# A change to a kernel

A Trainium2 kernel in raw Bass. Each change is traced through the code before it is run; then its result is given, and at the end why.

## The inputs

From the reference program:

~~~python
D_MODEL = 1024
BATCH = 1
SEQ = 256
DEPTH = 2
D_MIX = D_MODEL
HEAD_DIM = 64
M_WIDTH = D_MIX // 2
M_HEAD_DIM = 128
M_HEADS = M_WIDTH // M_HEAD_DIM
M_CHUNK = 64
CONV_W = 4
B_WIDTH = D_MIX // 4
B_HEADS = B_WIDTH // HEAD_DIM
MOBA_BLOCK = 256
MOBA_TOPK = 3
N_WIDTH = D_MIX // 4
N_HEADS = N_WIDTH // HEAD_DIM
CMP_LEN = 32
CMP_STRIDE = 16
CMP_HIDDEN = 128
SEL_BLOCK = 64
SEL_TOPK = 16
WINDOW = 512
Q_BLOCK = 64
D_FF = 4 * D_MODEL
ROPE_THETA = 500000.0
ROT_DIM = HEAD_DIM // 4
NORM_EPS = 1e-6
NEG = -1e30
BIG = 1e9
SPLITS = ((M_WIDTH,) * 4 + (M_HEADS, M_HEADS)
          + (B_WIDTH,) * 3
          + (N_WIDTH,) + (HEAD_DIM,) * 6
          + (3 * N_HEADS,))
D_IN = sum(SPLITS)
SPLIT_POINTS = tuple(int(v) for v in np.cumsum(SPLITS)[:-1])
GRID_W = 64
CTX_LEN = 256
N_MIXERS = 2
N_HEADS_2 = 8
N_KV_HEADS = 2
HEAD_DIM_2 = D_MODEL // N_HEADS_2
KV_REP = N_HEADS_2 // N_KV_HEADS
QKV_DIM = (N_HEADS_2 + 2 * N_KV_HEADS) * HEAD_DIM_2
Q_BLOCK_2 = 128
N_MOD = 6
def setup_inputs(seed=0):
    out = dict(first_inputs(seed))
    for name, value in second_inputs(seed + 1).items():
        if name != "x":
            out[name + "_2"] = value
    return out
def setup_inputs(seed=0):
    import zlib
    import numpy as np
    out = dict(_drawn_inputs(seed))
    spreads = {}
    factors = {'m_norm': 5.06,
     'moba_qk_norm': 8.0,
     'nsa_q_norm': 8.0,
     'nsa_k_norm': 8.0,
     'cmp_pe': 8.0,
     'norm_mix': 3.067,
     'ctx_2': 4.45,
     'norm1_gain_2': 8.0,
     'norm2_gain_2': 8.0,
     'q_norm_gain_2': 8.0,
     'k_norm_gain_2': 8.0,
     'attn_sinks_2': 8.0}
    for name, (base, spread) in spreads.items():
        noise = np.random.default_rng([zlib.crc32(name.encode()), seed]).standard_normal(out[name].shape)
        drawn = base * np.exp(spread * noise) if base else spread * noise
        out[name] = __import__('jax').numpy.asarray(drawn.astype(out[name].dtype))
    for name, factor in factors.items():
        out[name] = (out[name] * factor).astype(out[name].dtype)
    return out
~~~

## The kernel

This version passes the check below. Parts that the changes do not touch are left out, as marked.

~~~python
from contextlib import ExitStack
import numpy as np
import concourse.bass as bass
from concourse import mybir
P = 128
F32 = mybir.dt.float32
U32 = mybir.dt.uint32
ALU = mybir.AluOpType
ACT = mybir.ActivationFunctionType
AX = mybir.AxisListType.X
D = 1024
KT = D // P
S = 256
NT = S // P
DEPTH = 2
# ... lines 16 to 18 left out
MW, MH, MD = 512, 4, 128
HD = 64
NG = 22
# ... lines 22 to 26 left out
NC_CMP = S // 16 - 1
CMP_H = 128
H2, KV2, HD2 = 8, 2, 128
# ... lines 30 to 35 stand in the diff
    parts = {}
    i = np.arange(P)
    parts["ident"] = np.eye(P)
# ... lines 39 to 49 left out
    half = HD2 // 2
# ... lines 51 to 59 left out
    sel = np.zeros((P, 4, P))
    for h in range(4):
        sel[h, h] = 1.0
# ... lines 63 to 65 left out
    at = 0
# ... lines 67 to 71 left out
class Lane:
    def __init__(self, sem):
        self.sem, self.n, self.steps, self.seen = sem, 0, [], {}
    def waits(self, after):
        need = {}
        todo = list(after)
        while todo:
            a = todo.pop()
            if a is None:
                continue
            if isinstance(a, list):
                todo += a
                continue
            sem, v = a
            key = id(sem)
            if self.seen.get(key, 0) < v and (key not in need or need[key][1] < v):
                need[key] = (sem, v)
        for key, (_, v) in need.items():
            self.seen[key] = v
        return list(need.values())
    def do(self, fn, *after):
        self.n += 1
        self.steps.append((fn, self.waits(after), self.sem, 1))
        return (self.sem, self.n)
    def dma(self, count, out, in_, *after, scattered=False):
        count.n += 16
        self.steps.append((lambda e: e.dma_start(out, in_, allow_slow_non_contiguous=scattered), self.waits(after), count.sem, 16))
        return (count.sem, count.n)
    def play(self, e):
        for fn, waits, sem, by in self.steps:
# ... lines 102 to 107 stand in the diff
class Turns:
    def __init__(self, bufs):
        self.bufs, self.free, self.i = bufs, [[] for _ in bufs], 0
    def take(self):
        i = self.i % len(self.bufs)
        self.i += 1
        free, self.free[i] = self.free[i], None
        assert free is not None, "a buffer is taken before its last reader is known"
        return i, self.bufs[i], free
    def done(self, i, *counts):
        self.free[i] = list(counts)
# ... lines 119 to 125 stand in the diff
    def sem(self):
        self.used += 1
        return self.sems[self.used - 1]
    def count(self):
        return Count(self.sem())
    def play_pool(self, e):
        self.pool.play(e)
        if self.soft:
            for c in self.soft:
                e.wait_ge(c.sem, c.n)
            e.dma_reset()
    def run(self):
        with self.nc.Block() as block:
            block.sync(lambda e: self.sp.play(e))
            block.scalar(lambda e: self.act.play(e))
            block.vector(lambda e: self.dve.play(e))
            block.gpsimd(self.play_pool)
            block.tensor(lambda e: self.pe.play(e))
        self.nc.all_engine_barrier(sems_to_clear=range(self.sems[0].num, self.sems[self.used - 1].num + 1))
class Stream:
    def __init__(self, st, ring, plan):
        self.st, self.ring, self.plan = st, ring, plan
        self.counts = [st.count() for _ in ring]
        self.short = st.count()
        if any(len(p) > 2 for p in plan):
            st.soft.append(self.short)
        self.loaded, self.asked, self.at = [], 0, 0
        for _ in ring:
            self.load()
    def load(self, *after):
        if self.asked < len(self.plan):
# ... lines 157 to 161 left out
            else:
                for j, src in enumerate(parts):
                    landed = self.st.pool.dma(self.short, dst[:, j], src, *after)
            self.loaded.append((dst, landed))
            self.asked += 1
    def take(self):
        self.at += 1
        return self.loaded[self.at - 1]
    def done(self, *counts):
        self.load(*counts)
def mm_group(pairs):
    def fn(e):
        last = None
        for out, terms in pairs:
# ... lines 176 to 181 stand in the diff
        last = None
# ... lines 183 to 188 stand in the diff
        return lambda e: e.tensor_scalar(out, a, s1, None, op0)
    return lambda e: e.tensor_scalar(out, a, s1, s2, op0, op1)
def tt(out, a, b, op):
    return lambda e: e.tensor_tensor(out, a, b, op)
def stt(out, a, s, b, op0, op1):
    return lambda e: e.scalar_tensor_tensor(out=out, in0=a, scalar=s, in1=b, op0=op0, op1=op1)
# ... lines 195 to 198 left out
def cp(out, a):
    return lambda e: e.tensor_copy(out, a)
def af(out, a, func, bias=None, scale=1.0, acc=None):
    def fn(e):
        kw = {} if acc is None else {"accum_out": acc}
        if bias is not None:
            kw["bias"] = bias
        return e.activation(out, a, func, scale=scale, **kw)
    return fn
def flat(ap, pattern, **kw):
    return ap.rearrange(pattern, **kw)
def wide(ap, shape, *axes):
    for a in axes:
# ... lines 212 to 221 stand in the diff
def sigmoid_of(st, out, a, *after):
    t = st.dve.do(ts(out, a, -EXP_MAX, None, ALU.max), *after)
    t = st.act.do(af(out, out, ACT.Exp, scale=-1.0), t)
    t = st.dve.do(ts(out, out, 1.0, None, ALU.add), t)
    return st.dve.do(lambda e: e.reciprocal(out, out), t)
def first_block(st, sb, A, C, x, ring, l):
    pe, dve, act, pool, sp = st.pe, st.dve, st.act, st.pool, st.sp
    at = lambda name: A[name][bass.DynSlice(l, 1)]
    ident = C("ident")
    chunk = lambda w, c0, n: (lambda slot: slot[:, 0:KT * n].rearrange("p (k n) -> p k n", k=KT),
# ... lines 232 to 234 left out
    plan = [chunk(w_in, 0, 512), chunk(w_in, 512, 512), chunk(w_in, 1024, 512), chunk(w_in, 1536, 512)]
# ... lines 236 to 243 left out
    hT = sb["hT"]
# ... lines 245 to 250 left out
    QN = arena[:, 0:3072].rearrange("p (t s d) -> p t s d", t=NT, d=HD)
    QT = arena[:, 3072:6144].rearrange("p (s n) -> p s n", n=S)
# ... lines 253 to 263 left out
    par = st.count()
# ... lines 265 to 278 left out
    cols = sb["cols"]
    i, ps, free = st.ps.take()
# ... lines 281 to 289 left out
        ss, rs = sm(NT), sm(NT)
        a = [act.do(af(hn[:, t, :], x[:, t, :], ACT.Square, acc=ss[:, t:t + 1]), *after) for t in range(NT)]
        r = rms_scale(st, rs, ss, D, NT, C("m05")[:, 0:NT], a)
        ready = []
# ... lines 294 to 305 left out
        w, landed = ws.take()
        last = []
        for half in range(2):
# ... lines 309 to 324 left out
    def natural(out, w, landed, c0, n, off=0):
        i, ps, free = st.ps.take()
# ... lines 327 to 329 left out
    w, landed = ws.take()
    i, ps, t = natural(None, w, landed, 0, MW)
# ... lines 332 to 335 left out
    w, landed = ws.take()
    i, ps, t = natural(None, w, landed, 0, MW)
# ... lines 338 to 343 left out
    w, landed = ws.take()
    gi, gps, free = st.ps.take()
    gates = pe.do(mm_group([(gps[0:MH, 0, g * S:(g + 1) * S], [(w[:, k, g * MH:(g + 1) * MH], hT[:, k, :]) for k in range(KT)])
                            for g in range(2)]), landed, ready_h, free)
    i, ps, t = natural(None, w, landed, 8, 468)
# ... lines 349 to 353 left out
        w, landed = ws.take()
        n = nat_w[c + 1][1]
        i, ps, t = natural(None, w, landed, 0, n)
# ... lines 357 to 373 left out
    i, ps, free = st.ps.take()
# ... lines 375 to 381 left out
    bi, bps, free = st.ps.take()
    sel = C("sel").rearrange("p (h m) -> p h m", h=4)
# ... lines 384 to 406 left out
        i, ps, free = st.ps.take()
# ... lines 408 to 422 left out
    scr = sq[:, 0:NT * MW].rearrange("p (t n) -> p t n", t=NT)
# ... lines 424 to 433 left out
    rs = sm(NT * NG)
# ... lines 435 to 461 left out
    have_QT = []
    for q in range(6):
        i, ps, free = st.ps.take()
# ... lines 465 to 471 left out
        for half in range(2):
# ... lines 473 to 477 left out
    w, landed = ws.take()
    i, ps, free = st.ps.take()
# ... lines 480 to 488 left out
    i, ps, free = st.ps.take()
# ... lines 490 to 501 left out
    i, ps, free = st.ps.take()
# ... lines 503 to 507 left out
    i, ps, free = st.ps.take()
# ... lines 509 to 527 left out
    i, ps, free = st.ps.take()
# ... lines 529 to 532 left out
    i, ps, free = st.ps.take()
# ... lines 534 to 542 left out
    bufs = Turns([attn[:, 0:3072], attn[:, 3072:6144]])
    bufs.free = [[roped, mixed[0], hidden], [roped, mixed[0], hidden]]
# ... lines 545 to 585 left out
    ready = []
    for t in range(NT):
        i, ps, free = st.ps.take()
# ... lines 589 to 596 left out
        w, landed = ws.take()
        i, ps, t = natural(None, w, landed, 0, 512)
        ws.done(t)
        xv = x[:, :, c * 512:(c + 1) * 512]
        added = dve.do(tt(xv, xv, ps[:, :, :], ALU.add), t, ready)
# ... lines 602 to 606 left out
        w, landed = ws.take()
        i, ps, free = st.ps.take()
# ... lines 609 to 618 left out
    acc = (p0, p1)
    for c in range(8):
        w, landed = ws.take()
        def fn(e, c=c, w=w):
            for f in range(4):
                for t in range(NT):
                    for half in range(2):
# ... lines 626 to 631 stand in the diff
        xv = x[:, tl, :].rearrange("p (b n) -> p b n", b=2)
        fin = dve.do(tt(xv, xv, acc[tl][:, :, :], ALU.add), t)
    return fin
def in_turn(steps, width):
    waiting, running = list(steps), []
    while waiting or running:
        while waiting and len(running) < width:
            running.append(waiting.pop(0))
        for g in list(running):
            try:
# ... lines 642 to 657 stand in the diff
        used[0] += n
        return small[:, used[0] - n:used[0]]
    par = st.count()
    crow, gains, qkg, sub, sink = sb["crow"], sb["gains"], sb["qkg"], sb["sub"], sb["sink"]
# ... lines 662 to 668 left out
    have = act.dma(par, sub[:, 0:2, :], A["peer_sub_keys_2"][layer].rearrange("a k d -> k a d"))
    bias = Turns([(b, st.count()) for b in (sb["brow"][:, j, :] for j in range(3))])
    ws = Stream(st, sb["ring"], plan)
    i, ps, free = st.ps.take()
# ... lines 673 to 676 left out
    have_sub = dve.do(cp(sub[:, 2:4, :].rearrange("p a n -> p (a n)"), ps[:, 0, P:3 * P]), t)
    st.ps.done(i, have_sub)
    sg = sm(16)
# ... lines 680 to 687 stand in the diff
            b = act.dma(count, brow, A["ada_b_2"][layer:layer + 1, (first + c) * 512:(first + c + 1) * 512].to_broadcast([2, 512]), bfree, *after)
# ... lines 689 to 718 stand in the diff
    def transpose_H(g, *after):
        i, ps, free = st.ps.take()
        t = pe.do(turned([(ps[:, k // 4, (k % 4) * P:(k % 4 + 1) * P], H[:, g, k * P:(k + 1) * P]) for k in range(KT)], ident), *after, free)
# ... lines 722 to 724 left out
    def project(w, landed, tiles, after):
        i, ps, free = st.ps.take()
        t = pe.do(mm_group([(ps[:, j, :], [(hT[:, k, g * P:(g + 1) * P], w[:, k, :]) for k in range(KT)])
# ... lines 728 to 740 stand in the diff
            st.ps.done(i, e)
            have_Y.append(e)
# ... lines 743 to 755 stand in the diff
        if h0 == 0:
            t = dve.do(ts(r, r, HD2 ** -0.5, None, ALU.mult), t)
        for j, g in enumerate(tiles):
            y = Y[:, g, h0 * HD2:(h0 + nh) * HD2].rearrange("p (h d) -> p h d", d=HD2)
            a = dve.do(tt(y, y, wide(r[:, j * nh:(j + 1) * nh], [P, nh, HD2], 2), ALU.mult), t)
            a = dve.do(tt(y, y, qkg[:, gain:gain + 1, :].to_broadcast([P, nh, HD2]), ALU.mult), a, have)
# ... lines 762 to 768 stand in the diff
            tab = lambda name: wide(C(name)[:, g * 64 + a * 32:g * 64 + a * 32 + 32], [P, 10, 32], 1)
            ta = [tmp[:, j, :, a, :] for j in range(4)]
            dve.do(tt(ta[0], y1, tab("cos2"), ALU.mult), normed, u)
            dve.do(tt(ta[1], y2, tab("sin2"), ALU.mult))
            dve.do(tt(ta[2], y1, tab("sin2"), ALU.mult))
            v = dve.do(tt(ta[3], y2, tab("cos2"), ALU.mult))
# ... lines 775 to 790 stand in the diff
    stat = sm(12)
    done = {g: [] for g in q_tiles}
    def head(g, h):
# ... lines 794 to 796 left out
        mx, den, ex = (stat[:, 4 * j + a:4 * j + a + 1] for a in range(3))
        i, ps, free = st.ps.take()
        a = pe.do(mm_group([(ps[:, 0, 0:nk], [(QT[:, h, g * P:(g + 1) * P], QT[:, H2 + h // 4, lo:4 * P])])]), have_QT, free)
        src = ps[:, 0, 0:nk]
# ... lines 801 to 817 left out
        i, ps, free = st.ps.take()
# ... lines 819 to 822 left out
        i, ps, free = st.ps.take()
# ... lines 824 to 831 left out
    ready = [transpose_H(g, done[g]) for g in q_tiles]
    prod = Turns([bufs[:, 0:1024].rearrange("p (t n) -> p t n", t=2), bufs[:, 1024:2048].rearrange("p (t n) -> p t n", t=2)])
    all_done = [x_ for g in q_tiles for x_ in done[g]]
    prod.free = [all_done, all_done]
    res = []
    for c in range(2):
        w, landed = ws.take()
        for g in q_tiles[::2]:
            i, ps, t = project(w, landed, (g, g + 1), ready)
            bi, buf, bfree = prod.take()
# ... lines 842 to 844 left out
            for j in range(2):
                xv = xs[g + j][:, c * 512:(c + 1) * 512]
                e = dve.do(tt(xv, xv, buf[:, j, :], ALU.add), e)
            prod.done(bi, e)
# ... lines 849 to 858 stand in the diff
        w, landed = ws.take()
# ... lines 860 to 903 stand in the diff
ALL = 1 << 20
class LoopLane(Lane):
    def waits(self, after):
        flatten, todo = [], list(after)
        while todo:
            a = todo.pop(0)
            if isinstance(a, list):
                todo = a + todo
            elif a is not None:
                flatten.append(a)
        best = {}
        for a in flatten:
            key = (id(a[0]), len(a) == 3)
            if self.seen.get(key, 0) < a[1] and (key not in best or best[key][1] < a[1]):
                best[key] = a
        now = {key[0] for key in [*self.seen, *best] if not key[1]}
        best = {key: a for key, a in best.items() if not (key[1] and key[0] in now)}
        for key, a in best.items():
            self.seen[key] = a[1]
        return list(best.values())
    def play_turn(self, e, f, per_turn, go):
        for fn, waits, sem, by in self.steps:
            values = [e.to_reg(f * per_turn[id(w[0])][0] + min(w[1], per_turn[id(w[0])][0])
                             + (per_turn[id(w[0])][1] if len(w) == 2 else 0)) for w in waits]
            if waits:
                e.wait_ge(go, 1)
            for w, v in zip(waits, values):
                e.wait_ge(w[0], v)
            fn(e).then_inc(sem, by)
def weights(st, rt, g, *after):
    dve, act = st.dve, st.act
    dots, w, z1, z2 = rt["dots"], rt["w"], rt["z1"], rt["z2"]
    t = dve.do(tt(z1, dots, dots, ALU.mult), *after)
    t = dve.do(ts(z1, z1, GELU_C * 0.044715, GELU_C, ALU.mult, ALU.add), t)
    t = dve.do(tt(z1, z1, dots, ALU.mult), t)
    t = dve.do(ts(z1, z1, -EXP_MAX, None, ALU.max), t)
    t = act.do(af(z2, z1, ACT.Exp, scale=-1.0), t)
    t = dve.do(ts(z2, z2, 1.0, None, ALU.add), t)
    t = dve.do(lambda e: e.reciprocal(z2, z2), t)
    t = dve.do(tt(w, dots, z2, ALU.mult), t)
    return dve.do(tt(w, w, g, ALU.mult), t)
def gather_row(ring_slot, tab, idx, k, layer):
    return lambda e: e.indirect_dma_start(out=ring_slot, out_offset=None, in_=tab,
                                          in_offset=bass.IndirectOffsetOnAxis(ap=idx[:, k:k + 1], axis=0),
# ... lines 948 to 953 stand in the diff
    made = routing(st, rt, C, SC[:, 0, :], None, rt["idx"][:, 0, :], rt["g"][:, 0, :])
    for k in range(TOPK):
# ... lines 956 to 958 left out
        st.pool.steps.append((gather_row(ring[:, k, :], u_tab, rt["idx"][:, 0, :], k, layer), st.pool.waits([made]), c.sem, 16))
    last = (st.dve.sem, st.dve.n)
    st.dve.do(lambda e: e.memset(sb["psum"][:, 0:2, :], 0.0))
    routing(st, rt, C, SC[:, 1, :], last, rt["idx"][:, 1, :], rt["g"][:, 1, :])
    for k in range(TOPK):
        st.dve.do(dot_with(ring[:, k, :], lambda: sb["H"][:, 0, :], rt["dots"][:, k:k + 1]), (st.soft[k].sem, 16))
def experts(nc, st, sb, A, C, layer, tiles):
    rt, ring, H, PO, SC = sb["rt"], sb["gring"], sb["H"], sb["PO"], sb["SC"]
    u_tab, v_tab = (A[n].rearrange("l e d -> (l e) d") for n in ("peer_u_2", "peer_v_2"))
    st.dve, st.act, st.pe, st.pool = (LoopLane(x.sem) for x in (st.dve, st.act, st.pe, st.pool))
    dve, act, pe, pool = st.dve, st.act, st.pe, st.pool
    go = st.sem()
    NS = TOPK // 2
    u_slot, v_slot = [ring[:, j, :] for j in range(NS)], [ring[:, NS + j, :] for j in range(NS)]
    u_in, v_in = [st.count() for _ in range(NS)], [st.count() for _ in range(NS)]
    acc = sb["psum"][:, 0:2, :]
# ... lines 975 to 977 left out
    def add(k):
        def fn(e):
            for half in range(2):
                last = e.matmul(acc[:, half, :], rt["diag"][:, k, :], v_slot[k % NS][:, half * 512:(half + 1) * 512],
                                start=(k == 0), stop=(k == TOPK - 1))
            return last
        return fn
    size = {}
    for part in range(2):
        start = {id(x): x.n for x in (dve, act, pe, pool)}
        here = lambda lane, n: (lane.sem, start[id(lane)] + n)
        if part == 0:
            before = lambda lane, n: (lane.sem, ALL, "before") if n is None else (lane.sem, size[id(lane)] + n, "before")
# ... lines 991 to 993 left out
        idx, g, v_idx = rt["idx"][:, part, :], rt["g"][:, part, :], rt["v_idx"][:, part, :]
        next_idx = rt["idx"][:, 1 - part, :]
        kept = dve.do(cp(v_idx, idx), before(dve, None))
# ... lines 997 to 1002 left out
        made = routing(st, rt, C, rt["scores"], staged, idx, g)
# ... lines 1004 to 1007 left out
            dve.do(dot_with(u_slot[k % NS], (lambda q: lambda: at_tile(H, q))(tile), rt["dots"][:, k:k + 1]),
                   have_w, (u_in[k % NS].sem, 32 * part + 16 * (k // NS) + 16))
        size[id(dve)], size[id(act)] = dve.n - start[id(dve)], act.n - start[id(act)]
        for k in range(TOPK):
            pe.do(add(k), have_w, taken, (v_in[k % NS].sem, 32 * part + 16 * (k // NS) + 16))
        for k in range(TOPK):
# ... lines 1014 to 1018 left out
            ):
                count.n += 16
                pool.steps.append((fn, pool.waits(after), count.sem, 16))
    per_turn = {id(x.sem): (x.n, x.n) for x in (dve, act, pe, pool)}
    per_turn |= {id(s.sem): (s.n, 0) for s in u_in + v_in}
    def play(lane):
        def fn(e):
            if lane.n:
                e.sem_inc(lane.sem, lane.n)
# ... lines 1028 to 1035 left out
            if lane is dve:
                total = per_turn[id(pe.sem)][0] * (tiles * PH // 2 + 1)
                e.wait_ge(pe.sem, total)
                e.wait_ge(dve.sem, per_turn[id(dve.sem)][0] * (tiles * PH // 2 + 1))
                e.tensor_tensor(as_acc(PO[:, tiles - 1, :]), as_acc(PO[:, tiles - 1, :]), acc, ALU.add).then_inc(dve.sem, 1)
            if lane is pool:
                for s in u_in + v_in:
                    e.wait_ge(s.sem, s.n * tiles * (PH // 2))
                e.dma_reset()
        return fn
    with nc.Block() as block:
        block.scalar(play(act))
        block.vector(play(dve))
# ... lines 1049 to 1054 stand in the diff
        sems = [ctx.enter_context(nc.semaphore(f"count{i}")) for i in range(44)]
        psum = ctx.enter_context(nc.psum_tensor("psum", [P, 8, 512], F32))
        consts = mem("consts", [P, CONSTS.shape[1]])
        C = lambda name: consts[:, CONST_COLS[name][0]:CONST_COLS[name][0] + CONST_COLS[name][1]]
        x = mem("x", [P, NT, D])
        st = Stage(nc, sems, psum)
        c = st.count()
        st.sp.dma(c, consts[:, :], A["consts"])
# ... lines 1063 to 1068 stand in the diff
            for name, shape in (("hn", [P, NT, D]), ("hT", [P, KT, S]), ("arena", [P, 8192]), ("N", [P, NT, NAT]), ("sq", [P, NT * NG * HD]),
                                ("attn", [P, 6144]), ("small", [P, 640]), ("pe_rows", [32, P]), ("g6", [P, 6, HD]),
# ... lines 1071 to 1079 stand in the diff
            c = st.count()
            t = st.sp.dma(c, out.rearrange("o (t p) d -> p (o t) d", p=P), x[:, :, :])
            st.sp.do(lambda e: e.nop(), t)
# ... lines 1083 to 1137 stand in the diff
                    break
            st = Stage(nc, sems, psum)
            c = st.count()
# ... lines 1141 to 1154 left out
    A = {name: nc.dram_tensor(f"in_{name}", a.shape, F32, kind="ExternalInput").ap() for name, a in arrays.items()}
# ... lines 1156 to 1159 left out
~~~

## The check

Each version is built for the chip and then run in the instruction-level simulator with its race detector on. The run must end, and the outputs must be finite and agree with the reference within bounds. A version can fail by a data race, a semaphore race, a deadlock, NaN or inf, wrong values, a read of memory that it has not written, or a refusal by the build. The simulator fills memory that was never written with NaN and refuses most reads of bytes that still belong to an earlier tile.

## Change 1, to the kernel above

~~~diff
--- before.py
+++ after.py
@@ -30,6 +30,7 @@
 N_MOD = 6
 PH, TOPK, NK = 8, 16, 128
 NE = NK * NK
+COLUMN_US, STEP_US = 4 / 2400, 0.7
 GELU_C = 2.0 * float(np.sqrt(2.0 / np.pi))
 CONST_COLS = {}
 def constant_table():
@@ -102,6 +103,20 @@
             for s, v in waits:
                 e.wait_ge(s, v)
             fn(e).then_inc(sem, by)
+class PacedLane(Lane):
+    def __init__(self, sem):
+        super().__init__(sem)
+        self.beside, self.rate, self.due = None, 0.0, 0.0
+    def do(self, fn, *after):
+        done = super().do(fn, *after)
+        self.due += self.rate * (fn.us + STEP_US)
+        while self.beside is not None and self.due >= 1.0:
+            self.due -= 1.0
+            try:
+                next(self.beside)
+            except StopIteration:
+                self.beside = None
+        return done
 class Count:
     def __init__(self, sem):
         self.sem, self.n = sem, 0
@@ -119,7 +134,7 @@
 class Stage:
     def __init__(self, nc, sems, psum):
         self.nc, self.sems, self.used = nc, sems, 0
-        self.pe, self.dve, self.act = Lane(self.sem()), Lane(self.sem()), Lane(self.sem())
+        self.pe, self.dve, self.act = PacedLane(self.sem()), Lane(self.sem()), Lane(self.sem())
         self.pool, self.sp = Lane(self.sem()), Lane(self.sem())
         self.soft = []
         self.ps = Turns([psum[:, 2 * i:2 * i + 2, :] for i in range(4)])
@@ -176,6 +191,7 @@
             for i, (a, b) in enumerate(terms):
                 last = e.matmul(out, a, b, start=(i == 0), stop=(i == len(terms) - 1))
         return last
+    fn.us = sum(len(terms) * int(np.prod(terms[0][1].shape[1:])) for _, terms in pairs) * COLUMN_US
     return fn
 def turned(items, ident):
     def fn(e):
@@ -183,6 +199,7 @@
         for out, a in items:
             last = e.transpose(out, a, ident[0:a.shape[0], 0:a.shape[0]])
         return last
+    fn.us = len(items) * P * COLUMN_US
     return fn
 def ts(out, a, s1, s2, op0, op1=None):
     if op1 is None:
@@ -212,10 +229,10 @@
         ap = ap.unsqueeze(a)
     return ap.to_broadcast(shape)
 class Memory:
-    def __init__(self, nc, ctx):
-        self.nc, self.ctx = nc, ctx
+    def __init__(self, nc, ctx, prefix=""):
+        self.nc, self.ctx, self.prefix = nc, ctx, prefix
     def __call__(self, name, shape, dt=F32):
-        return self.ctx.enter_context(self.nc.sbuf_tensor(f"sb_{name}", shape, dt))
+        return self.ctx.enter_context(self.nc.sbuf_tensor(f"sb_{self.prefix}{name}", shape, dt))
 def rms_scale(st, out, ss, width, n, m05, *after):
     a = st.dve.do(ts(out, ss, 1.0 / width, EPS, ALU.mult, ALU.add), *after)
     return st.pool.do(tt(out, out, m05, ALU.pow), a)
@@ -626,6 +643,7 @@
                         last = e.matmul(acc[t][:, half, :], uT[:, 4 * c + f, t * P:(t + 1) * P], w[:, f, half * 512:(half + 1) * 512],
                                         start=(c == 0 and f == 0), stop=(c == 7 and f == 3))
             return last
+        fn.us = 4 * NT * D * COLUMN_US
         t = pe.do(fn, squared[c], landed, f0, f1)
         ws.done(t)
     for tl in range(NT):
@@ -642,16 +660,18 @@
                 next(g)
             except StopIteration:
                 running.remove(g)
-def attention_block(st, sb, A, C, xs, layer):
+def attention_block(st, sb, A, C, xs, kept, layer, part):
     pe, dve, act, pool, sp = st.pe, st.dve, st.act, st.pool, st.sp
-    last = layer == DEPTH - 1
+    context, latents, last = part == "context", part == "latents", part == "last"
     ident, sel = C("ident"), C("sel").rearrange("p (h m) -> p h m", h=4)
     chunk = lambda w, c: (lambda slot: slot[:, :].rearrange("p (k n) -> p k n", k=KT),
                           w.rearrange("(k p) n -> p k n", p=P)[:, :, c * 512:(c + 1) * 512])
     ada, wqkv, wo, wq = A["ada_w_2"][layer], A["w_qkv_2"][layer], A["w_o_2"][layer], A["peer_w_q_2"][layer]
-    plan = [chunk(ada, c) for c in range(6)] + [chunk(wqkv, c) for c in range(3)] + [chunk(wo, c) for c in range(2)]
-    plan += [chunk(ada, c) for c in range(6, 12)] + [chunk(wq, c) for c in range(4)]
-    q_tiles = [0, 1] if last else [0, 1, 2, 3]
+    ada_chunks = [chunk(ada, c) for c in range(12)] if not latents else []
+    plan = ada_chunks[:6] + [chunk(wqkv, c) for c in range(3)] + [chunk(wo, c) for c in range(2)]
+    plan += ada_chunks[6:] + [chunk(wq, c) for c in range(4)]
+    q_tiles = [2, 3] if context else [0, 1]
+    h_tiles = [0, 1, 2, 3] if last else q_tiles
     mod, H, hT, Y, QT, bufs, small = sb["mod"], sb["H"], sb["hT2"], sb["Y"], sb["QT2"], sb["bufs"], sb["small2"]
     used = [0]
     def sm(n):
@@ -680,8 +700,17 @@
     t = sigmoid_of(st, sg, cT, e)
     have_c = dve.do(tt(cT, cT, sg, ALU.mult), t)
     c_of = cT.rearrange("p (v k) -> p v k", v=2)
-    mrows = Turns([sb["mrow"][:, j, :] for j in range(2)])
-    def modulation(first, norm_gain, *after):
+    mrows = Turns([(sb["mrow"][:, j, :], st.count()) for j in range(2)])
+    spill = st.count()
+    spilled, kv_spilled = None, None
+    def modulation(first, norm_gain, kinds, *after):
+        nonlocal spilled
+        if latents:
+            for j in range(3):
+                t = act.dma(par, mod[:, 0, j, :], kept["mod"][0:1, first // 2 + j, :].to_broadcast([P, D]), *after)
+            made.append(dve.do(stt(mod[:, 0, 1, :], mod[:, 0, 1, :], 1.0, gains[:, norm_gain, :], ALU.add, ALU.mult), t, have))
+            made.append(t)
+            return
         for c in range(6):
             w, landed = ws.take()
             bi, (brow, count), bfree = bias.take()
@@ -689,30 +718,32 @@
             i, ps, free = st.ps.take()
             t = pe.do(mm_group([(ps[0:2, 0, :], [(c_of[:, :, k], w[:, k, :]) for k in range(KT)])]), landed, have_c, free)
             ws.done(t)
-            mi, mrow, mfree = mrows.take()
+            mi, (mrow, kept_count), mfree = mrows.take()
             e = dve.do(tt(mrow, ps[0:2, 0, :], brow, ALU.add), t, b, mfree, *after)
             st.ps.done(i, e)
             bias.done(bi, e)
             i, ps, free = st.ps.take()
-            t = pe.do(mm_group([(ps[:, v, :], [(sel[0:2, v, :], mrow)]) for v in range(2)]), e, free)
-            mrows.done(mi, t)
+            t = pe.do(mm_group([(ps[:, v, :], [(sel[0:2, v, :], mrow)]) for v in kinds]), e, free)
+            if context:
+                spilled = act.dma(kept_count, kept["mod"][:, (first + c) // 2, (c % 2) * 512:(c % 2 + 1) * 512], mrow, e)
+            mrows.done(mi, t, spilled)
             dst = mod[:, :, c // 2, (c % 2) * 512:(c % 2 + 1) * 512]
             if c // 2 == 1:
-                for v in range(2):
+                for v in kinds:
                     e = dve.do(stt(dst[:, v, :], ps[:, v, :], 1.0, gains[:, norm_gain, (c % 2) * 512:(c % 2 + 1) * 512], ALU.add, ALU.mult), t, have, *after)
                 made.append(e)
             else:
-                e = act.do(af(dst, ps[:, :, :], ACT.Copy), t, *after)
+                e = act.do(af(dst[:, kinds[0]:kinds[-1] + 1, :], ps[:, kinds[0]:kinds[-1] + 1, :], ACT.Copy), t, *after)
                 made.append(e)
             st.ps.done(i, e)
     def norm_modulate(tiles, *after):
         ss, rs = sm(4), sm(4)
-        a = [act.do(af(H[:, g, :], xs[g], ACT.Square, acc=ss[:, g:g + 1]), *after) for g in tiles]
+        a = [act.do(af(H[:, g, :], xs[g], ACT.Square, acc=ss[:, j:j + 1]), *after) for j, g in enumerate(tiles)]
         n = len(tiles)
         r = rms_scale(st, rs[:, 0:n], ss[:, 0:n], D, n, C("m05")[:, 0:n], a)
         ready = []
-        for g in tiles:
-            t = dve.do(stt(H[:, g, :], xs[g], rs[:, g:g + 1], mod[:, g // 2, 1, :], ALU.mult, ALU.mult), r, made)
+        for j, g in enumerate(tiles):
+            t = dve.do(stt(H[:, g, :], xs[g], rs[:, j:j + 1], mod[:, g // 2, 1, :], ALU.mult, ALU.mult), r, made)
             t = dve.do(tt(H[:, g, :], H[:, g, :], mod[:, g // 2, 0, :], ALU.add), t)
             ready.append(transpose_H(g, t))
         return ready
@@ -728,13 +759,25 @@
                             for j, g in enumerate(tiles)]), landed, after, free)
         return i, ps, t
     made = []
-    modulation(0, 0)
-    ready = norm_modulate([0, 1, 2, 3])
+    joined = None
+    if latents:
+        back = st.count()
+        for src, dst in ((kept["xc"], sb["xc"][:, :, :]), (kept["PO"], H[:, 2:4, :])):
+            act.dma(back, dst, src.rearrange("t p n -> p t n"))
+        t = act.dma(back, mod[:, 1, 2, :], kept["mod"][1:2, 5, :].to_broadcast([P, D]))
+        act.dma(back, QT[:, H2:H2 + KV2, 2 * P:4 * P], kept["kT"].rearrange("p (h n) -> p h n", h=KV2))
+        have_kv = act.dma(back, Y[:, 2:4, (H2 + KV2) * HD2:(H2 + 2 * KV2) * HD2], kept["v"].rearrange("p (t n) -> p t n", t=2))
+        for j in range(2):
+            t = dve.do(tt(H[:, 2 + j, :], H[:, 2 + j, :], mod[:, 1, 2, :], ALU.mult), t, have_kv)
+            joined = dve.do(tt(xs[2 + j], xs[2 + j], H[:, 2 + j, :], ALU.add), t)
+    modulation(0, 0, [1] if context else [0, 1])
+    rows_spilled = [(count.sem, count.n) for _, count in mrows.bufs if context]
+    ready = norm_modulate(h_tiles)
     have_Y = []
     for c in range(3):
         w, landed = ws.take()
         for g in (0, 2):
-            if g not in q_tiles and c < 2:
+            if g not in (q_tiles if c < 2 else h_tiles):
                 continue
             i, ps, t = project(w, landed, (g, g + 1), ready)
             e = act.do(af(Y[:, g:g + 2, c * 512:(c + 1) * 512], ps[:, :, :], ACT.Copy), t)
@@ -743,13 +786,13 @@
         ws.done(t)
     rs = sm(40)
     nq = len(q_tiles)
-    parts = [(0, H2, q_tiles, 0, rs[:, 0:8 * nq]), (H2, KV2, [0, 1, 2, 3], 1, rs[:, 32:40])]
+    parts = [(0, H2, q_tiles, 0, rs[:, 0:8 * nq]), (H2, KV2, h_tiles, 1, rs[:, 32:32 + 2 * len(h_tiles)])]
     normed = []
     for h0, nh, tiles, gain, r in parts:
         for j, g in enumerate(tiles):
             y = Y[:, g, h0 * HD2:(h0 + nh) * HD2]
             scr = QT[:, :].rearrange("p h n -> p (h n)")[:, 0:nh * HD2]
-            t = dve.do(tt(scr, y, y, ALU.mult), have_Y, normed)
+            t = dve.do(tt(scr, y, y, ALU.mult), have_Y, normed, rows_spilled)
             t = dve.do(red(r[:, j * nh:(j + 1) * nh], scr.rearrange("p (h d) -> p h d", d=HD2), ALU.add), t)
             normed = [t]
         t = rms_scale(st, r, r, HD2, len(tiles) * nh, C("m05")[:, 0:len(tiles) * nh], t)
@@ -762,7 +805,7 @@
             normed.append(a)
     tmp = bufs[:, 0:2560].rearrange("p (j h a d) -> p j h a d", j=4, h=10, a=2)
     u = None
-    for g in (0, 1):
+    for g in (0, 1) if not context else ():
         y = Y[:, g, 0:10 * HD2].rearrange("p (h a b d) -> p h a b d", h=10, a=2, b=2)
         for a in range(2):
             y1, y2 = y[:, :, a, 0, :], y[:, :, a, 1, :]
@@ -775,16 +818,19 @@
             dve.do(tt(y1, ta[0], ta[1], ALU.subtract), v)
             w_ = dve.do(tt(y2, ta[2], ta[3], ALU.add))
         u = w_
-    have_QT = []
+    have_QT = [have_kv] if latents else []
     for hp in range(5):
-        tiles = q_tiles if hp < 4 else [0, 1, 2, 3]
-        n = len(tiles) * P
+        tiles = q_tiles if hp < 4 else h_tiles
+        cols = slice(tiles[0] * P, (tiles[-1] + 1) * P)
         i, ps, free = st.ps.take()
         t = pe.do(turned([(ps[:, j, g * P:(g + 1) * P], Y[:, g, (2 * hp + j) * HD2:(2 * hp + j + 1) * HD2]) for j in range(2) for g in tiles], ident),
                   u, normed, free)
-        t = act.do(af(QT[:, 2 * hp:2 * hp + 2, 0:n], ps[:, :, 0:n], ACT.Copy), t, normed)
+        t = act.do(af(QT[:, 2 * hp:2 * hp + 2, cols], ps[:, :, cols], ACT.Copy), t, normed, rows_spilled)
         st.ps.done(i, t)
         have_QT.append(t)
+    if context:
+        act.dma(spill, kept["kT"].rearrange("p (h n) -> p h n", h=KV2), QT[:, H2:H2 + KV2, 2 * P:4 * P], t)
+        kv_spilled = act.dma(spill, kept["v"].rearrange("p (t n) -> p t n", t=2), Y[:, 2:4, (H2 + KV2) * HD2:(H2 + 2 * KV2) * HD2], have_Y)
     pbufs = Turns([(bufs[:, 1536 * j:1536 * j + 512], bufs[:, 1536 * j + 512:1536 * j + 1024], bufs[:, 1536 * j + 1024:1536 * j + 1536], j) for j in range(2)]
                   + [(sb["bufs3"][:, 0:512], sb["bufs3"][:, 512:1024], sb["bufs3"][:, 1024:1536], 2)])
     pbufs.free = [[u], [u], []]
@@ -849,10 +895,10 @@
             res.append(e)
         ws.done(t)
     made = []
-    modulation(6, 1, res)
+    modulation(6, 1, [1] if context else [0], res, joined)
     ready = norm_modulate(q_tiles, res)
     SC = sb["SC"]
-    n = len(q_tiles) * P
+    n, first = len(q_tiles) * P, q_tiles[0]
     qb = Turns([sb["bufs3"][:, 0:512], sb["bufs3"][:, 512:1024], sb["bufs3"][:, 1024:1536]])
     qb.free = [all_done] * 3
     for c in range(4):
@@ -860,44 +906,66 @@
         for b in range(4):
             blk = 4 * c + b
             i, ps, free = st.ps.take()
-            t = pe.do(mm_group([(ps[:, 0, 0:n], [(w[:, k, b * P:(b + 1) * P], hT[:, k, 0:n]) for k in range(KT)])]), landed, ready, free)
+            t = pe.do(mm_group([(ps[:, 0, 0:n], [(w[:, k, b * P:(b + 1) * P], hT[:, k, first * P:first * P + n]) for k in range(KT)])]), landed, ready, free)
             bi, buf, bfree = qb.take()
             e = act.do(af(buf[:, 0:n], ps[:, 0, 0:n], ACT.Copy), t, bfree)
-            s_ = pe.do(mm_group([(ps[:, 1, g * P:(g + 1) * P], [(buf[:, g * P:(g + 1) * P], sub[:, 2 + blk % 2, :])]) for g in q_tiles]), e, have_sub)
+            s_ = pe.do(mm_group([(ps[:, 1, j * P:(j + 1) * P], [(buf[:, j * P:(j + 1) * P], sub[:, 2 + blk % 2, :])]) for j in range(len(q_tiles))]), e, have_sub)
             qb.done(bi, s_)
-            f = dve.do(cp(SC[:, 0:len(q_tiles) * PH, :].rearrange("p (g h) n -> p g h n", h=PH)[:, :, blk // 2, (blk % 2) * P:(blk % 2 + 1) * P],
-                          ps[:, 1, 0:n].rearrange("p (g n) -> p g n", n=P)), s_, have_QT, all_done)
+            f = dve.do(cp(SC[:, :, :].rearrange("p (g h) n -> p g h n", h=PH)[:, :, blk // 2, (blk % 2) * P:(blk % 2 + 1) * P],
+                          ps[:, 1, 0:n].rearrange("p (g n) -> p g n", n=P)), s_, have_QT, all_done, kv_spilled)
             st.ps.done(i, e, f)
         ws.done(t)
-    dve.do(lambda e: e.memset(sb["PO"][:, :, :], 0.0), all_done)
-def routing(queue, rt, C, scores, after, idx, g):
+    if not context:
+        dve.do(lambda e: e.memset(sb["PO"][:, :, :], 0.0), all_done)
+        return
+    mods_spilled = [(count.sem, count.n) for _, count in mrows.bufs]
+    for name, src in (("H", H[:, 2:4, :]), ("xc", sb["xc"][:, :, :]), ("SC", SC[:, :, :].rearrange("p (g h) n -> p g (h n)", h=PH))):
+        t = sp.dma(spill, kept[name].rearrange("t p n -> p t n"), src, f, ready, res)
+    sp.do(lambda e: e.nop(), t, mods_spilled)
+def routing(*arguments):
+    steps = routing_steps(*arguments)
+    while True:
+        try:
+            next(steps)
+        except StopIteration as end:
+            return end.value
+def routing_steps(queue, rt, C, scores, after, idx, g):
     dve, act = queue.dve, queue.act
     v, ix, cand, cand2, tv, tp, abu, abf, ixf, eq, pick = (rt[n] for n in ("v", "ix", "cand", "cand2", "tv", "tp", "abu", "abf", "ixf", "eq", "pick"))
     def top16(vals, idxs, a, b, t):
         x = dve.do(lambda e: e.max(vals[:, 0:8], a), t)
+        yield
         dve.do(lambda e: e.max_index(idxs[:, 0:8], vals[:, 0:8], a), x)
+        yield
         x = dve.do(lambda e: e.match_replace(b, vals[:, 0:8], a, -3.0e38), x)
+        yield
         x = dve.do(lambda e: e.max(vals[:, 8:16], b), x)
+        yield
         return dve.do(lambda e: e.max_index(idxs[:, 8:16], vals[:, 8:16], b), x)
     t = after
     for half in range(2):
-        t = top16(v[:, half, :], ix[:, half, :], scores[:, half * NK:(half + 1) * NK], cand2[:, 0:NK], t)
+        t = yield from top16(v[:, half, :], ix[:, half, :], scores[:, half * NK:(half + 1) * NK], cand2[:, 0:NK], t)
     copied = t
     sums = cand[:, :].rearrange("p (a b) -> p a b", a=TOPK)
     t = dve.do(tt(sums, wide(v[:, 0, :], [P, TOPK, TOPK], 2), wide(v[:, 1, :], [P, TOPK, TOPK], 1), ALU.add), t)
-    t = top16(tv, tp, cand, cand2, t)
+    yield
+    t = yield from top16(tv, tp, cand, cand2, t)
+    yield
     m = dve.do(ts(rt["nm"], tv[:, 0:1], -1.0, None, ALU.mult), t)
     ex = act.do(af(rt["ex"], tv, ACT.Exp, bias=rt["nm"], acc=rt["z"]), m)
     dve.do(lambda e: e.tensor_scalar(abu[:, 0, :], tp, 4, None, ALU.logical_shift_right), t)
     t = dve.do(lambda e: e.tensor_scalar(abu[:, 1, :], tp, TOPK - 1, None, ALU.bitwise_and), t)
+    yield
     t = dve.do(cp(abf, abu), t)
     t2 = dve.do(cp(ixf, ix), copied)
     iota = C("iota")
     for half in range(2):
         q = dve.do(tt(eq[:, half], wide(abf[:, half, :], [P, TOPK, TOPK], 2), wide(iota, [P, TOPK, TOPK], 1), ALU.is_equal), t)
+        yield
         q = dve.do(tt(eq[:, half], eq[:, half], wide(ixf[:, half, :], [P, TOPK, TOPK], 1), ALU.mult), q, t2)
     t = dve.do(red(pick.rearrange("p a k -> p (a k)"), eq.rearrange("p a k j -> p (a k) j"), ALU.add), q)
     made = dve.do(stt(idx, pick[:, 0, :], float(NK), pick[:, 1, :], ALU.mult, ALU.add), t)
+    yield
     r = dve.do(lambda e: e.reciprocal(rt["z"], rt["z"]), ex)
     dve.do(ts(g, rt["ex"], rt["z"], None, ALU.mult), r)
     return made
@@ -948,6 +1016,64 @@
                                           element_offset=layer * NE * D)
 def dot_with(slot, h, out):
     return lambda e: e.scalar_tensor_tensor(out=slot, in0=slot, scalar=1.0, in1=h(), op0=ALU.mult, op1=ALU.mult, accum_out=out)
+def context_experts(st, ex, A, C, kept, l):
+    dve, act, pool, sp, rt = st.dve, st.act, st.pool, st.sp, ex["rt"]
+    H, PO, SC = ex["H"], ex["PO"], ex["SC"].rearrange("p (h n) -> p h n", h=PH)
+    u_tab, v_tab = (A[n].rearrange("l e d -> (l e) d") for n in ("peer_u_2", "peer_v_2"))
+    slots = Turns([(ring, st.count()) for ring in ex["ring"]])
+    st.soft += [c for _, c in slots.bufs]
+    par = st.count()
+    at = lambda name: kept[name][bass.DynSlice(l, 1)].rearrange("o p n -> (o p) n")
+    act.dma(par, H, at("H"))
+    have = act.dma(par, SC, at("SC"))
+    cleared = dve.do(lambda e: e.memset(PO, 0.0))
+    idx, g = (lambda f: rt["idx"][:, f % 3, :]), (lambda f: rt["g"][:, f % 3, :])
+    routed, weighed = {}, {}
+    waiting = []
+    def gather(tab, f, k, use):
+        i, (buf, count), free = slots.take()
+        count.n += 16
+        pool.steps.append((gather_row(buf, tab, idx(f), k, 0), pool.waits([routed[f], free]), count.sem, 16))
+        landed = (count.sem, count.n)
+        waiting.append(lambda: slots.done(i, use(buf, k, landed)))
+        while len(waiting) > len(slots.bufs) - 3:
+            waiting.pop(0)()
+    def dot(buf, k, landed):
+        return dve.do(dot_with(buf, lambda: H, rt["dots"][:, k:k + 1]), landed, have)
+    def add(f):
+        def fn(buf, k, landed):
+            return dve.do(stt(PO, buf, rt["w"][:, k:k + 1], PO, ALU.mult, ALU.add), landed, weighed[f], cleared)
+        return fn
+    def weigh(f):
+        weighed[f] = weights(st, rt, g(f))
+    for f in range(2):
+        routed[f] = yield from routing_steps(st, rt, C, SC[:, f, :], have, idx(f), g(f))
+    for k in range(TOPK):
+        gather(u_tab, 0, k, dot)
+        yield
+    waiting.append(lambda: weigh(0))
+    for f in range(PH):
+        steps = routing_steps(st, rt, C, SC[:, f + 2, :], have, idx(f + 2), g(f + 2)) if f + 2 < PH else iter(())
+        for k in range(TOPK):
+            if f + 1 < PH:
+                gather(u_tab, f + 1, k, dot)
+                yield
+            gather(v_tab, f, k, add(f))
+            for _ in range(3 if TOPK // 2 <= k < TOPK - 1 else 1 << 10 if k == TOPK - 1 else 0):
+                try:
+                    next(steps)
+                except StopIteration as end:
+                    if end.value is not None:
+                        routed[f + 2] = end.value
+                    break
+            yield
+        if f + 1 < PH:
+            waiting.append(lambda f=f: weigh(f + 1))
+    for use in waiting:
+        use()
+    out = st.count()
+    t = sp.dma(out, at("PO"), PO, (dve.sem, dve.n))
+    sp.do(lambda e: e.nop(), t)
 def first_head(st, sb, A, C, layer):
     rt, ring, SC = sb["rt"], sb["gring"], sb["SC"]
     u_tab = A["peer_u_2"].rearrange("l e d -> (l e) d")
@@ -1049,6 +1175,47 @@
         block.gpsimd(play(pool))
         block.tensor(play(pe))
     nc.all_engine_barrier(sems_to_clear=range(st.sems[0].num, st.sems[st.used - 1].num + 1))
+ROUTE = (("v", 32), ("ix", 32), ("cand", 256), ("cand2", 256), ("tv", 16), ("tp", 16), ("abu", 32), ("abf", 32), ("ixf", 32), ("eq", 512), ("pick", 32),
+         ("nm", 1), ("z", 1), ("ex", 16), ("idx", 48), ("g", 48), ("dots", 16), ("w", 16), ("z1", 16), ("z2", 16))
+ROUTE_COLS = sum(n for _, n in ROUTE)
+GATHERS_PER_US = 0.62
+def routing_buffers(buf):
+    rt, at = {}, 0
+    for name, n in ROUTE:
+        rt[name] = buf[:, at:at + n]
+        at += n
+    for name in ("v", "ix", "abu", "abf", "ixf", "pick", "idx", "g"):
+        rt[name] = rt[name].rearrange("p (a k) -> p a k", k=TOPK)
+    rt["eq"] = rt["eq"].rearrange("p (a k j) -> p a k j", a=2, j=TOPK)
+    for name in ("ix", "tp", "abu", "idx"):
+        rt[name] = rt[name].bitcast(U32)
+    return rt
+def second_block_memory(mem, x, psum):
+    sb = {"psum": psum}
+    for name, shape in (("mod", [P, 2, 3, D]), ("H", [P, 4, D]), ("gring", [P, TOPK, D]), ("scores", [P, 11264]),
+                        ("work", [P, 4608]), ("xc", [P, NT, D]), ("small2", [P, 128]), ("gains", [P, 2, D]),
+                        ("crow", [8, 2, P]), ("qkg", [P, 2, HD2]), ("sub", [P, 4, P]), ("sink", [P, H2])):
+        sb[name] = mem(name, shape)
+    gflat = flat(sb["gring"][:, :, :], "p k n -> p (k n)")
+    sb["ring"] = [gflat[:, 4096 * i:4096 * (i + 1)] for i in range(3)]
+    sb["hT2"] = gflat[:, 12288:16384].rearrange("p (k n) -> p k n", k=KT)
+    big, work = sb["scores"], sb["work"]
+    sb["Y"] = big[:, 0:6144].rearrange("p (g n) -> p g n", g=4)
+    sb["QT2"] = big[:, 6144:11264].rearrange("p (h n) -> p h n", h=10)
+    at = NT * PH * 2 * NK
+    sb["SC"] = big[:, 0:at].rearrange("p (f n) -> p f n", n=2 * NK)
+    routes = big[:, at:at + ROUTE_COLS + 2 * NK + 2 * TOPK]
+    at = 11264 - 2560
+    sb["brow"] = big[0:2, at:at + 1536].rearrange("p (j n) -> p j n", j=3)
+    sb["mrow"] = big[0:2, at + 1536:at + 2560].rearrange("p (j n) -> p j n", j=2)
+    sb["bufs"], sb["bufs3"] = work[:, 0:3072], work[:, 3072:4608]
+    sb["PO"] = work[:, 0:2 * D].rearrange("p (g n) -> p g n", g=NT)
+    rt = routing_buffers(routes)
+    rt["diag"] = flat(sb["gains"][:, :, :], "p a n -> p (a n)").rearrange("p (k n) -> p k n", k=TOPK)
+    rt["scores"] = routes[:, ROUTE_COLS:ROUTE_COLS + 2 * NK]
+    rt["v_idx"] = routes[:, ROUTE_COLS + 2 * NK:].rearrange("p (a k) -> p a k", a=2).bitcast(U32)
+    sb["rt"] = rt
+    return sb, [x[:, 0, :], x[:, 1, :], sb["xc"][:, 0, :], sb["xc"][:, 1, :]]
 def build(nc, A, out, upto=99):
     with ExitStack() as ctx:
         mem = Memory(nc, ctx)
@@ -1063,6 +1230,19 @@
         t = st.sp.dma(c, x[:, :, :], A["x"].rearrange("o (t p) d -> p (o t) d", p=P))
         st.sp.do(lambda e: e.nop(), t)
         st.run()
+        kept = {name: nc.dram_tensor(f"kept_{name}", shape, F32).ap() for name, shape in (
+            ("mod", (2, N_MOD, D)), ("kT", (P, KV2 * S)), ("v", (P, 2 * KV2 * HD2)), ("H", (2, P, D)), ("xc", (2, P, D)),
+            ("SC", (2, P, PH * 2 * NK)), ("PO", (2, P, D)))}
+        with ExitStack() as block_memory:
+            sb, xs = second_block_memory(Memory(nc, block_memory, "c_"), x, psum)
+            st = Stage(nc, sems, psum)
+            c = st.count()
+            t = st.sp.dma(c, sb["xc"][:, :, :], A["ctx_2"].rearrange("o (t p) d -> p (o t) d", p=P))
+            st.sp.do(lambda e: e.nop(), t)
+            st.run()
+            st = Stage(nc, sems, psum)
+            attention_block(st, sb, A, C, xs, kept, 0, "context")
+            st.run()
         with ExitStack() as block_memory:
             m1 = Memory(nc, block_memory)
             sb = {}
@@ -1071,9 +1251,15 @@
                                 ("cw2", [P, 2, HD]), ("cols", [P, KT, 8]), ("kv", [16, 4 * HD])):
                 sb[name] = m1(name, shape)
             ring = [m1(f"ring{i}", [P, 4096]) for i in range(2)]
+            ex = {name: m1(f"ex_{name}", [P, n])[:, :] for name, n in (("H", D), ("PO", D), ("SC", PH * 2 * NK))}
+            ex["ring"] = [m1(f"ex_ring{i}", [P, D])[:, :] for i in range(8)]
+            ex["rt"] = routing_buffers(m1("ex_route", [P, ROUTE_COLS]))
             with nc.Fori(0, DEPTH) as l:
                 st = Stage(nc, sems, psum)
+                st.pe.beside, st.pe.rate = context_experts(st, ex, A, C, kept, l), GATHERS_PER_US
                 first_block(st, sb, A, C, x, ring, l)
+                for _ in st.pe.beside or ():
+                    pass
                 st.run()
         if upto == 1:
             st = Stage(nc, sems, psum)
@@ -1083,55 +1269,20 @@
             st.run()
             return
         with ExitStack() as block_memory:
-            m2 = Memory(nc, block_memory)
-            sb = {"psum": psum}
-            for name, shape in (("mod", [P, 2, 3, D]), ("H", [P, 4, D]), ("gring", [P, TOPK, D]), ("scores", [P, 11264]),
-                                ("work", [P, 4608]), ("xc", [P, NT, D]), ("small2", [P, 128]), ("gains", [P, 2, D]),
-                                ("crow", [8, 2, P]), ("qkg", [P, 2, HD2]), ("sub", [P, 4, P]), ("sink", [P, H2])):
-                sb[name] = m2(name, shape)
-            gflat = flat(sb["gring"][:, :, :], "p k n -> p (k n)")
-            sb["ring"] = [gflat[:, 4096 * i:4096 * (i + 1)] for i in range(3)]
-            sb["hT2"] = gflat[:, 12288:16384].rearrange("p (k n) -> p k n", k=KT)
-            big, work = sb["scores"], sb["work"]
-            sb["Y"] = big[:, 0:6144].rearrange("p (g n) -> p g n", g=4)
-            sb["QT2"] = big[:, 6144:11264].rearrange("p (h n) -> p h n", h=10)
-            at = 4 * PH * 2 * NK
-            sb["SC"] = big[:, 0:at].rearrange("p (f n) -> p f n", n=2 * NK)
-            sb["brow"] = big[0:2, at:at + 1536].rearrange("p (j n) -> p j n", j=3)
-            sb["mrow"] = big[0:2, at + 1536:at + 2560].rearrange("p (j n) -> p j n", j=2)
-            sb["bufs"], sb["bufs3"] = work[:, 0:3072], work[:, 3072:4608]
-            sb["PO"] = work[:, 0:4096].rearrange("p (g n) -> p g n", g=4)
-            rt = {"diag": flat(sb["gains"][:, :, :], "p a n -> p (a n)").rearrange("p (k n) -> p k n", k=TOPK)}
-            for name, n in (("scores", 256), ("v", 32), ("ix", 32), ("cand", 256), ("cand2", 256), ("tv", 16), ("tp", 16), ("abu", 32), ("abf", 32),
-                            ("ixf", 32), ("eq", 512), ("pick", 32), ("nm", 1), ("z", 1), ("ex", 16), ("idx", 32), ("v_idx", 32), ("g", 32), ("dots", 16), ("w", 16), ("z1", 16), ("z2", 16)):
-                rt[name] = big[:, at:at + n]
-                at += n
-            for name in ("v", "ix", "abu", "abf", "ixf", "pick", "idx", "v_idx", "g"):
-                rt[name] = rt[name].rearrange("p (a k) -> p a k", a=2)
-            rt["eq"] = rt["eq"].rearrange("p (a k j) -> p a k j", a=2, j=TOPK)
-            for name in ("ix", "tp", "abu", "idx", "v_idx"):
-                rt[name] = rt[name].bitcast(U32)
-            sb["rt"] = rt
-            xs = [x[:, 0, :], x[:, 1, :], sb["xc"][:, 0, :], sb["xc"][:, 1, :]]
-            st = Stage(nc, sems, psum)
-            c = st.count()
-            t = st.sp.dma(c, sb["xc"][:, :, :], A["ctx_2"].rearrange("o (t p) d -> p (o t) d", p=P))
-            st.sp.do(lambda e: e.nop(), t)
-            st.run()
+            sb, xs = second_block_memory(Memory(nc, block_memory, "l_"), x, psum)
             for layer in range(DEPTH):
-                tiles = 2 if layer == DEPTH - 1 else 4
                 st = Stage(nc, sems, psum)
-                attention_block(st, sb, A, C, xs, layer)
+                attention_block(st, sb, A, C, xs, kept, layer, "last" if layer == DEPTH - 1 else "latents")
                 st.run()
                 if upto == 2 + 2 * layer:
                     break
                 st = Stage(nc, sems, psum)
                 first_head(st, sb, A, C, layer)
                 st.run()
-                experts(nc, Stage(nc, sems, psum), sb, A, C, layer, tiles)
+                experts(nc, Stage(nc, sems, psum), sb, A, C, layer, NT)
                 st = Stage(nc, sems, psum)
-                for g in range(tiles):
-                    t = st.dve.do(tt(sb["PO"][:, g, :], sb["PO"][:, g, :], sb["mod"][:, g // 2, 2, :], ALU.mult))
+                for g in range(NT):
+                    t = st.dve.do(tt(sb["PO"][:, g, :], sb["PO"][:, g, :], sb["mod"][:, 0, 2, :], ALU.mult))
                     t = st.dve.do(tt(xs[g], xs[g], sb["PO"][:, g, :], ALU.add), t)
                 st.run()
                 if upto == 3 + 2 * layer:
~~~

### Trace

1. The diff in order.
 - `PacedLane` replaces the PE `Lane`; each `pe.do` may advance a generator. `fn.us` is added to `mm_group`, `turned` and the final accumulation.
 - `Memory` gains a name prefix.
 - `attention_block` gains `kept` and `part`. The context part spills modulation rows, K, V, H, xc and SC to DRAM; the latents part reloads them. Tile lists and column ranges follow `part`.
 - `routing` becomes a generator with a driver.
 - `context_experts` is new: 8 ring buffers with their own counts, `par`, `out`, and instructions on the DVE, ACT, Pool and SP lanes.
 - `second_block_memory` lays out `scores`, `work` and the routing buffers anew.
 - `build` adds a context stage, runs the context experts beside `first_block`, and leaves two latent tiles for `experts`.

2. `PacedLane`. Does interleaving break wait elision or make a cycle? `Lane.waits` elides against `self.seen`, kept in the order of that lane's own steps, and interleaved steps append in that order. Each wait names a count already emitted, so the emission order is topological. No cycle comes from here. Every `pe.do` needs `fn.us`; the printed builders set it, and `add(k)` in `experts` goes through `LoopLane`, which does not read it.

3. Context spills. `mrows` carries a count per row, and `mrows.done(mi, t, spilled)` makes the next writer wait for the PE read and the DMA. `mrow` lies at columns 10240 to 11263 of `scores`, inside `QT2` (6144 to 11263). Both the `scr` write and the QT copy take `rows_spilled`. K and V spill as 16 and 32 on `spill`; the `SC` writes wait for `kv_spilled`. The three SP DMAs wait for `f`, so they raise `spill` only after 32 was reached. The `nop` waits for the last value, 80, and for the row counts. Closed.

4. Latents reload. `back` receives five DMAs, 80 in all. `joined` work waits for both `t` and `have_kv`, the latter being 80. The reloaded K columns are 2P to 4P of the two KV heads, and the copied ones are columns 0 to 2P, disjoint. `have_QT` starts with `have_kv`. `mod[:, 0, j, :]` is loaded on `par`, with a cumulative last value. Closed.

5. `context_experts`, slots. There are 8 buffers, and `waiting` is trimmed to 5, so `take` never meets an unfinished slot. FIFO order is dots 0 to 15 of f=0, `weigh(0)`, then dot(1,0), add(0,0), dot(1,1), add(0,1), and so on, then `weigh(1)`. `weighed[f]` therefore exists before `add(f)` is used.

6. Index reuse. `idx(f+2)` shares a slot with `idx(f-1)`. Its routing starts at k=8 of f; at least 16 gathers have followed the last v gather of f-1, and the lag is 5, so DVE has already waited for those gathers to land. For f=7 `steps` is empty and `routed[7]` was set at f=5. Closed.

7. Routing at f=1 waits only for `have`. Its first `max` writes `v`, read in routing 0 before a long chain of own-semaphore waits. Its ACT write of `ex` and `z` waits for a later DVE count, hence after routing 0's read. Closed.

8. Same-engine order of the dots. `dot` is `dve.do(dot_with(buf, lambda: H, rt["dots"][:, k:k + 1]), landed, have)`. Then `weigh` is `weighed[f] = weights(st, rt, g(f))`, with no `after`, and its first step is `t = dve.do(tt(z1, dots, dots, ALU.mult), *after)`. For f=0, dot 15 is followed on DVE by this read of `dots` with an empty wait list unless a routing step falls between. None does: `weigh(0)` is popped in k=0 to 2 of f=0, when routing 2 has not begun, though an unrelated `first_block` DVE step may fall between them. Does any wait order it? The landed waits concern gathers; a gather's `free` covers a use 8 gathers back, not dot 15. The Trainium skill's VectorE page says the DRAIN does not make a same-engine read after write safe, and that a small statistic read by the next instruction was stale without a semaphore.

9. The accumulation. `add` does `stt(PO, buf, rt["w"][:, k:k + 1], PO, ALU.mult, ALU.add)` after `landed, weighed[f], cleared`. From the second add of an f, `weighed[f]` and `cleared` are already in `seen`; only `landed` remains. Add k reads the `PO` that add k-1 wrote. For f=7 there are no u gathers, so adds run 0, 1, 2, ... 15, from the second on with only landing waits. Gather of add 1 waited for the use that last held that slot, eight gathers earlier; its landing does not imply add 0 is finished. Could interleaved `first_block` steps supply a DVE own-semaphore wait? Only by accident of pacing, and the final `for use in waiting` loop emits its last uses, five or so adds, directly after each other with nothing between. No increment and wait orders those pairs.

10. Is such a pair a matter for this code? The same engine's dependencies elsewhere carry waits: `normed` guards the rewrite of `scr`, `have_w` guards `dots` in `experts`, and the last `PO` add there is preceded by `e.wait_ge(dve.sem, ...)`. Here even `cleared` is waited for. The chain on `PO` has none. Two instructions in flight on DVE thus write and read the same 4 KiB per partition unordered.

11. Space. `ex` adds 4+4+8+32 KiB and 1426 columns, about 53.6 KiB, beside `first_block`. `CONSTS` is partly left out, so the total cannot be formed; a refusal stays possible. In `second_block_memory`, routes span 4096 to 5809 columns, below 11264; `PO` takes 2048 of `work`. Semaphores: 5 lanes plus 10 new and the visible first-block counts stay under 44 as far as printed.

12. Weighing. Spills, reloads, slots and index reuse close. The unordered `dots` read and the `PO` accumulation on VectorE do not, and the tail pairs exist on every schedule. The expected first report is a data race on `dots` or `PO`; a space refusal is the lesser risk.

Verdict before the run: it fails with a data race (chance of passing: 27 in 100).

### Result

The version failed with a data race.

~~~text
RaceCondition: Single-core race (core 0)
READ(sb_ex_route) without proper synchronization with prior op WRITE(sb_ex_route) which is DVE instruction #246, but this READ is only synchronized with DVE instructions through #245.
Prior Instruction I-1945 : DVE TensorScalarPtr wait:S[count9]>=32 out=[dt.float32@sb_ex_ring0_set:[[1024, 128], [1, 1024]], dt.float32@sb_ex_route_set+1370:[[1426, 128], [1, 1]]] in=[dt.float32@sb_ex_ring0_set:[[1024, 128], [1, 1024]], 1, dt.float32@sb_ex_H_set:[[1024, 128], [1, 1024]]] op0=AluOpType.mult reverse0=False op1=AluOpType.mult reverse1=False apply_transpose=False is_tensor_scalar_addr=False is_scalar_tensor_tensor=True is_tensor_tensor_scan=False negate_second_output=False  update:S[count1]++1
Current Instruction I-1960 : DVE TensorTensor out=[dt.float32@sb_ex_route_set+1394:[[1426, 128], [1, 16]]] in=[dt.float32@sb_ex_route_set+1362:[[1426, 128], [1, 16]], dt.float32@sb_ex_route_set+1362:[[1426, 128], [1, 16]]] op=AluOpType.mult  update:S[count1]++1
~~~

## Trying a fix

Step 8 found it: I-1945, DVE #246, writes dots 15 at column 1370; I-1960 reads columns 1362 to 1377, synchronized only through #245. `weights(st, rt, g(f))` needs the last DVE count. Step 9's `PO` chain shares the slip; each add needs its predecessor's count.

~~~diff
--- before.py
+++ after.py
@@ -1027,5 +1027,5 @@
     act.dma(par, H, at("H"))
     have = act.dma(par, SC, at("SC"))
-    cleared = dve.do(lambda e: e.memset(PO, 0.0))
+    summed = [dve.do(lambda e: e.memset(PO, 0.0))]
     idx, g = (lambda f: rt["idx"][:, f % 3, :]), (lambda f: rt["g"][:, f % 3, :])
     routed, weighed = {}, {}
@@ -1043,8 +1043,9 @@
     def add(f):
         def fn(buf, k, landed):
-            return dve.do(stt(PO, buf, rt["w"][:, k:k + 1], PO, ALU.mult, ALU.add), landed, weighed[f], cleared)
+            summed[0] = dve.do(stt(PO, buf, rt["w"][:, k:k + 1], PO, ALU.mult, ALU.add), landed, weighed[f], summed)
+            return summed[0]
         return fn
     def weigh(f):
-        weighed[f] = weights(st, rt, g(f))
+        weighed[f] = weights(st, rt, g(f), (dve.sem, dve.n))
     for f in range(2):
         routed[f] = yield from routing_steps(st, rt, C, SC[:, f, :], have, idx(f), g(f))
~~~

When `weigh` is popped, `dve.n` covers all sixteen dots and every add already emitted; `summed` makes each add wait for the memset or the previous add. Both name earlier DVE counts, so no cycle, semaphore or buffer is added. The build already reached simulation, which lessens the space risk. The latents reload, the new expert layout and the final values come after the stop and may hide a second fault, but their printed waits look closed, so passing is likelier. Chance of passing: 72 in 100.

The patched version passed the check.

The run confirms the patch's three edits together; the `PO` chain was not tested alone, nor anything on a chip. The patch cures the fault. "writes dots 15" is false: `dots` starts at 1362, so 1370 is column 8. `(dve.sem, dve.n)` can also take in a `first_block` step, which this read does not need. A `kv_spilled` wait at `modulation(6, ...)` is worth trying, though no run tested it: `mrow` lies over the K spill's source.

## Why change 1 failed

The checker's rule decides it: a read must be synchronized with the earlier write, on the same engine too. Gathers 8 to 15 each wait through `free` for the dot eight gathers back, so their landings cover dots 0 to 7 and none of dots 8 to 15. No earlier lines lost a guard: `context_experts` is new, and its call of `weights` passed no `after`.

On a chip the VectorE page of the Trainium skill says the DRAIN does not make a same-engine read after write safe, but one intervening DVE op removed the measured staleness. Dot 8 has seven dots between. Whether dot 15 stands next to the read depends on left-out `first_block` lines, so harm from this pair is unclear. No chip run is shown.

The trace in hindsight. The trace's verdict was right, and step 8 decided it: `weights` with no `after`, and `free` reaching only eight gathers back. It looked at dot 15 alone, where the checker stopped at the first of eight uncovered dots.

Step 1 is false where it says the latents part reloads what the context part spilled: it reloads the modulation rows, K, V and xc, and `PO` in place of H and SC, which `context_experts` reads back. Step 3's "Closed" does not weigh the second `modulation`, whose `mrow` lies over the K columns being spilled, with no printed wait on `kv_spilled`; that write waits for `b`, a later DMA of the same queue, which orders the spill's read only within one ring. The check did not report it. Step 10's "`have_w` guards `dots`" rests on left-out lines. Step 11's space doubt fell away once the simulator ran. The `PO` race of step 9 is likely but was never named by a message; the patched version chains it through `summed`.

To carry over. When an instruction reads what earlier compute instructions of the same engine wrote, check that it waits, directly or through other waits, on a count that covers the last of those writes, or that an explicit drain of that engine or a draining barrier with that engine stands between. Of the compute of engines other than the one that issued the transfer, a wait for data to land covers only what the issuing engine had waited for by then, directly or through other waits.
